# A change to a kernel

A Trainium2 kernel in raw Bass for eight cores. Each change is traced through the code before it is run; then its result is given, and at the end why.

## The inputs

From the reference program:

~~~python
D_MODEL = 1024
BATCH = 8
SEQ = 2048
DEPTH = 1
DEC_BATCH = 128
DEC_SEQ = 8
PAST_LEN = 16384
PAGE_SIZE = 128
D_A = D_MODEL
D_B = D_MODEL
K_A = 3
K_B = 31
PLE_DIM = 256
EPS = 1e-6
LN_EPS = 1e-5
SPLITS = [D_A, 2 * D_A, 3 * D_A, 4 * D_A,
          4 * D_A + D_B, 4 * D_A + 2 * D_B, 4 * D_A + 3 * D_B,
          4 * D_A + 3 * D_B + D_MODEL]
D_IN = 4 * D_A + 3 * D_B + 2 * D_MODEL
kernel_name = "hybrid_shortconv_conformer_conv_decoder_step"
def setup_inputs(seed: int = 0) -> dict:
    key = jax.random.key(seed)
    ks = jax.random.split(key, 24)
    f32 = jnp.float32
    def nrm(k, shape, scale):
        return jax.random.normal(k, shape, f32) * scale
    return {
        "x_prompt": nrm(ks[0], (BATCH, SEQ, D_MODEL), 1.0),
        "x_sample": nrm(ks[1], (DEC_BATCH, DEC_SEQ, D_MODEL), 1.0),
        "state_conv_a": nrm(ks[2], (DEPTH, DEC_BATCH, K_A - 1, D_A), 1.0),
        "state_conv_b": nrm(ks[3], (DEPTH, DEC_BATCH, K_B - 1, D_B), 0.5),
        "p_prompt": nrm(ks[4], (DEPTH, BATCH, SEQ, PLE_DIM), 1.0),
        "p_sample": nrm(ks[5], (DEPTH, DEC_BATCH, DEC_SEQ, PLE_DIM), 1.0),
        "g_mix": 1.0 + nrm(ks[6], (DEPTH, D_MODEL), 0.02),
        "w_in": nrm(ks[7], (DEPTH, D_MODEL, D_IN), D_MODEL ** -0.5),
        "w_conv_a": nrm(ks[8], (DEPTH, K_A, D_A), K_A ** -0.5),
        "w_out_a": nrm(ks[9], (DEPTH, D_A, D_MODEL), D_A ** -0.5),
        "w_conv_b": nrm(ks[10], (DEPTH, K_B, D_B), K_B ** -0.5),
        "b_conv_b": nrm(ks[11], (DEPTH, D_B), 0.02),
        "ln_g": 1.0 + nrm(ks[12], (DEPTH, D_B), 0.02),
        "ln_b": nrm(ks[13], (DEPTH, D_B), 0.02),
        "w_out_b": nrm(ks[14], (DEPTH, D_B, D_MODEL), D_B ** -0.5),
        "w_o": nrm(ks[15], (DEPTH, D_MODEL, D_MODEL), D_MODEL ** -0.5),
        "w_pe": nrm(ks[16], (DEPTH, PLE_DIM, D_MODEL), PLE_DIM ** -0.5),
        "g_ple": 1.0 + nrm(ks[17], (DEPTH, D_MODEL), 0.02),
        "w_pg": nrm(ks[18], (DEPTH, D_MODEL, D_MODEL), D_MODEL ** -0.5),
        "g_final": 1.0 + nrm(ks[19], (D_MODEL,), 0.02),
    }
~~~

## The kernel

This version passes the check below. Parts that the changes do not touch are left out, as marked.

~~~python
import collections
import contextlib
import numpy as np
import concourse.bass as bass
import concourse.mybir as mybir
from concourse.bass_utils import run_bass_kernel_spmd
F32 = mybir.dt.float32
BF16 = mybir.dt.bfloat16
AF = mybir.ActivationFunctionType
ALU = mybir.AluOpType
D = 1024
NCH = 8
# ... lines 13 to 37 left out
def unit_order():
    units = []
    for b in range(len(BLOCKS)):
        o = [("bg", 0), ("bv", 0), ("bg", 1), ("bv", 1)]
        for j in range(NCH):
            o += [("ah", j), ("ac", j), ("az", j), ("ab", j)]
# ... lines 44 to 56 left out
WCOL = dict(bg=5, bv=4, ah=2, ac=1, az=3, ab=0, ga=7, zb=6, gb=8)
# ... lines 58 to 101 left out
def x_order():
    o = []
    for b, blk in enumerate(BLOCKS):
        o += [("next", n) for n in FIRST[b]]
        o.append(("own", blk["g0"]))
        for t in range(blk["nt"]):
            if t + 1 < blk["nt"] and not (b == 0 and t == 6):
                o.append(("own", blk["g0"] + t + 1))
            if b == 0 and t == 5:
                o += [("next", 7), ("own", 7), ("next", 8)]
# ... lines 112 to 147 left out
COUNTERS = (
    ["bg", "bv", "ah", "ac", "az", "ab", "ga", "oa", "zb", "gb", "ob"]
    + ["turned", "conv", "lnsum", "proj", "turn", "emb", "gate"]
# ... lines 151 to 173 left out
def build_program():
# ... lines 175 to 199 left out
    with contextlib.ExitStack() as st:
# ... lines 201 to 274 left out
        unit_done = dict(bg=s.bg, bv=s.bv, ah=s.ah, ac=s.ac, az=s.az, ab=s.ab, ga=s.ga, oa=s.oa, zb=s.zb, gb=s.gb,
                         ob=s.ob)
        unit_out = dict(bg=s.e_bg, bv=s.e_bv, ah=s.e_ah, ac=s.sext, az=s.e_az, ab=s.e_ab, ga=s.e_ga, oa=s.e_oa,
# ... lines 278 to 317 left out
        def tensor_program(e):
# ... lines 319 to 324 left out
            def slot_free(t):
# ... lines 326 to 329 left out
                elif t - n >= NSLOT[b]:
                    ob, okind, oj = UNITS[t - NSLOT[b]]
                    pe.wait_ge(unit_out[okind], unit_count(ob, okind, oj))
                elif b == 1:
# ... lines 334 to 345 left out
            def from_u(b, kind, j, ready=None):
                t = UPOS[b, kind, j]
                w = weights(t)
                slot_free(t)
                for lo, hi in columns(0):
                    if b == 0:
                        pe.wait_ge(s.ut, 8)
                    else:
                        for n in range(lo // 128, hi // 128):
                            pe.wait_ge(s_und[n % 2], 16 * (n // 2 + 1))
                    for k in range(NCH):
                        if ready and lo == 512 and k == 3:
                            ready()
                        if ready and lo == 512 and k == 5:
                            weights(t + 1)
                        if ready and lo == 512 and k == 6:
                            slot_free(t + 1)
                        if b == 1 and lo == 512 and k == 7:
                            pe.wait_ge(s.und0, 16 * 5)
                            if NU < t <= NU + 6 * NCH:
                                emptied(t - 1)
                            if t == NU + 6 * NCH + 1:
                                pe.wait_ge(s.t1, 16)
                            for n in range(NCH):
                                mm(sf(kind, j), w[:, 128 * n:128 * n + 128], uT[:, n, NP:TM], n == 0, n == 7)
                        i = mm(pf(b, kind, j, lo, hi), w[:, 128 * k:128 * k + 128], uT[:, k, lo:hi], k == 0, k == 7)
                i.then_inc(unit_done[kind], 1)
# ... lines 373 to 382 left out
            def conv_ready(b, j):
# ... lines 384 to 392 left out
                elif j > 0:
# ... lines 394 to 398 left out
            def conv(b, j):
                v = j % 2
                at, step, extra = CONV_AT[b]
                conv_ready(b, j)
                for r in range(16):
                    for q in range(4):
                        g = 16 * q + r
                        i = mm(psf[32 * q:32 * q + 32, at + step * r:at + step * r + extra + NCOL],
                               wcv[v][0:96, 32 * g:32 * g + 32],
                               R[v][0:96, g * W + NSEQ - extra:g * W + NSEQ + NCOL], True, True, (0, 32 * q))
                i.then_inc(s.conv, 1)
# ... lines 410 to 435 left out
                    fill(6)
                turn(5)
                fill(2)
                part(0, 0, 512).then_inc(s.bg, 1)
                turn(6)
                part(1, 0, 512).then_inc(s.bv, 1)
                turn(7)
                part(0, 512, 768)
                part(1, 512, 768)
                part(0, 768, 1024).then_inc(s.bg, 1)
                part(1, 768, 1024).then_inc(s.bv, 1)
                part(2, 0, 512).then_inc(s.bg, 1)
                part(2, 512, 1024).then_inc(s.bg, 1)
                part(3, 0, 512).then_inc(s.bv, 1)
                part(3, 512, 1024).then_inc(s.bv, 1)
            def norm_sums(b):
                TQ = (NP + BLOCKS[b]["ns"]) // 4
                pe.wait_ge(s.csum, 8 * b + 8)
                pe.wait_ge(s.csumsq, 7 * b + 7)
                for q in range(4):
                    for bank, src in ((6, accs), (7, accq)):
                        i = mm(ps[32 * q:32 * q + 32, bank, 0:TQ], onesq[:], src[:, TQ * q:TQ * q + TQ], True, True,
                               (0, 32 * q))
                i.then_inc(s.lnsum, 1)
            def pair_free(b, kind, t):
                before = pair_before(b, kind, t)
                if before is not None:
                    okind, ot = before
                    if okind == "T":
                        pe.wait_ge(s.u2c, 2 * b + 2)
                    else:
                        pe.wait_ge(pair_out[okind], BLOCKS[b]["g0"] + ot + 1)
            def proj(b, t):
                pair_free(b, "A", t)
                p = pair_of(b, "A", t)
                for k in range(NCH):
                    pe.wait_ge(s.m, 8 * b + k + 1)
                    pe.wait_ge(s_wo[k], 16 * (b + 1))
                    for h in range(2):
                        i = mm(ps[:, p + h, :], mT[:, k, 128 * t:128 * t + 128], wo_t[k][:, 512 * h:512 * h + 512],
                               k == 0, k == 7)
                i.then_inc(s.proj, 1)
            def embed(b, t):
                pair_free(b, "pe", t)
                p = pair_of(b, "pe", t)
                pe.wait_ge(s.pt, 16 * (b + 1))
                for q in range(2):
                    pe.wait_ge(s_we[q], 16 * (b + 1))
                    for h in range(2):
                        i = mm(ps[:, p + h, :], pT[:, q, 128 * t:128 * t + 128], wpe_t[q][:, 512 * h:512 * h + 512],
                               q == 0, q == 1)
                i.then_inc(s.emb, 1)
            def gate(b, t):
                pair_free(b, "pg", t)
                p = pair_of(b, "pg", t)
                if t < 2:
                    pe.wait_ge(s.u2c, 2 * b + t + 1)
                else:
                    pe.wait_ge(s_u2d[t % 3], 16 * TURNS[b, t])
                closing = b == 1 and t == 8
                order = [(k, h) for h in range(2) for k in range(NCH)] if closing else \
                    [(k, h) for k in range(NCH) for h in range(2)]
                for k, h in order:
                    pe.wait_ge(s.wscaled, 8 * b + k + 1)
                    i = mm(ps[:, p + h, :], u2T[t % 3][:, k, :], wpg_t[k][:, 512 * h:512 * h + 512], k == 0, k == 7)
                    if closing and k == 7:
                        i.then_inc(s.gate, 1)
                if not closing:
                    i.then_inc(s.gate, 1)
            def turn_tile(b, t):
                pe.wait_ge(s.xbf, XBF[b, t])
                for k in range(NCH):
                    i = e.transpose(out=psb[:, pair_of(b, "T", 0) + t, 128 * k:128 * k + 128],
                                    in_=xb[t][:, 128 * k:128 * k + 128], identity=idb[:])
                i.then_inc(s.turn, 1)
            for b, blk in enumerate(BLOCKS):
                if b == 0:
                    head()
                else:
                    for j in range(2):
# ... lines 516 to 539 stand in the diff
                for kind, j in (u[1:] for u in UNITS[b * NU + 6 * NCH:(b + 1) * NU]):
                    if kind in ("oa", "ob"):
                        from_y(b, kind, j)
                    else:
                        from_u(b, kind, j)
                    if kind == "ga" and j == 0:
                        norm_sums(b)
                pe.wait_ge(s.lnv, 6 * (b + 1))
                proj(b, 0)
                pe.wait_ge(s.e_oa, 8 * b + 8)
                pe.wait_ge(s.e_gb, 8 * b + 8)
                proj(b, 1)
                pe.wait_ge(s.e_ob, 8 * b + 8)
                turn_tile(b, 0)
                for kind, t in PAIRS[b][3:]:
                    if kind == "A":
                        proj(b, t)
                    elif kind == "pe":
                        embed(b, t)
                    else:
                        gate(b, t)
                        if t == 0:
                            turn_tile(b, 1)
        def scalar_program(e):
            ac = Engine(e)
            def square_rows(kind, i, src, col, n=D, dst=junk):
                ac.wait_ge(s.squared, SQPOS[kind, i])
                e.activation(out=dst[:, 0:n], in_=src, func=AF.Square, scale=0.0625 if kind == "a" else 0.03125,
                             accum_out=ssq[:, col:col + 1]).then_inc(s.squared, 1)
            def head_tanh(j, h):
                n = 2 * j + h + 1
                ac.wait_ge(s.bg, n)
                dst = t_gate if j == 0 else t_sq
                bank = HEAD_BANK["bg", j][h]
                e.activation(out=dst[:, 512 * h:512 * h + 512], in_=ps[:, bank, :], func=AF.Tanh,
                             scale=0.5).then_inc(s.e_bg, 1)
            def glu_tanh(b, j):
                c, T = 8 * b + j, NP + BLOCKS[b]["ns"]
                ac.wait_ge(s.bg, c + 3)
                if b == 1 and j == 0:
                    ac.wait_ge(s.eadd, 7)
                ac.wait_ge(s.e_bv, c + 2)
                e.activation(out=t_gate[:, 0:T], in_=pf(b, "bg", j, 0, T), func=AF.Tanh, scale=0.5).then_inc(s.e_bg, 1)
            def conv_halo(b, j):
                c, v = 8 * b + j, j % 2
                if b == 0:
                    ac.wait_ge(s.tt, c + 1)
                    e.copy(out=halo_t[:, j, :, :], in_=tt[v][:, :, W - 2:W]).then_inc(s.vkept, 1)
                else:
                    ac.wait_ge(s.vkept, j + 1)
                    if j >= 2:
                        ac.wait_ge(s_rr[v], 192 * (c // 2))
                    else:
                        ac.wait_ge(s.proj, 8)
                    e.copy(out=tt[v][:, :, NSEQ:NSEQ + 2], in_=halo_t[:, j, :, :]).then_inc(s.vhalo, 1)
            def sample_history(j):
                v = j % 2
                ac.wait_ge(s_vh[v], 16 * (j // 2 + 1))
                ac.wait_ge(s_rr[v], 192 * ((8 + j) // 2 + 1))
                e.activation(out=R[v][0:96, :].rearrange("p (g w) -> p g w", w=W)[:, :, 0:NSEQ],
                             in_=RS[v][0:96, :].rearrange("p (g n) -> p g n", n=NSEQ), func=AF.Copy,
                             scale=2.0).then_inc(s.vhist, 1)
            def square_conv(b, j):
                c, T = 8 * b + j, NP + BLOCKS[b]["ns"]
                ac.wait_ge(s.t2, c + 1)
                if b == 1:
                    ac.wait_ge(s.csamp, j + 1)
                if j == 0:
                    dst = accq
                    if b == 0:
                        ac.wait_ge(s.ut, 8)
                    else:
                        ac.wait_ge(s.xnn, 9)
                        ac.wait_ge(s.und0, 16 * 5)
                        ac.wait_ge(s.und1, 16 * 4)
                else:
                    dst = t_sq
                    ac.wait_ge(s.csumsq, 7 * b + j - 1)
                    ac.wait_ge(s.e_bv, 4)
                    if b == 1:
# ... lines 620 to 661 left out
            def merge_gate(b, kind, j):
# ... lines 663 to 665 left out
                    dst = tmp[0]
                    if j == 0:
                        ac.wait_ge(s.e_bv, 8 * b + 10)
                    else:
                        ac.wait_ge(s.e_oa, 8 * b + j)
                else:
                    dst = tmp[closing_tmp(kind, j)]
                    p = CLOSING.index((kind, j))
                    if p == 0:
                        ac.wait_ge(s.e_oa, 8 * b + 3)
                    elif p < 4:
                        ac.wait_ge(s.yb, 8 * b + [0, 7, 8, 6][p])
                    else:
                        okind, oj = CLOSING[p - 4]
                        ac.wait_ge(s.e_oa if okind == "ga" else s.m, 8 * b + oj + 1)
                e.activation(out=dst[:, 0:T], in_=pf(b, kind, j, 0, T), func=AF.Tanh, scale=0.5).then_inc(
                    unit_out[kind], 1)
            def norm_gate(b, j):
                c, T = 8 * b + j, NP + BLOCKS[b]["ns"]
                ac.wait_ge(s.zb, c + 1)
                if j == 0:
                    ac.wait_ge(s.sext, 8 * b + 8)
                elif j < 3:
                    ac.wait_ge(s.ya, 8 * b + 8)
                else:
                    ac.wait_ge(s.yb, 8 * b + j - 2)
                e.activation(out=tmp[1 + j % 3][:, 0:T], in_=pf(b, "zb", j, 0, T), func=AF.Silu).then_inc(s.e_zb, 1)
            def norm_silu(b, j):
                T, tx = NP + BLOCKS[b]["ns"], tmp[5 - j % 2]
                ac.wait_ge(s.nadd, 8 * b + j + 1)
                e.activation(out=tx[:, 0:T], in_=tx[:, 0:T], func=AF.Silu, scale=vcol(V_LNG, j),
                             bias=vcol(V_LNB, j)).then_inc(s.ynorm, 1)
            def scale_gate_rows(b, k):
                ac.wait_ge(s_wp[k], 16 * (b + 1))
                e.activation(out=wpg_t[k], in_=wpg_t[k], func=AF.Copy, scale=vcol(V_GPLE, k)).then_inc(s.wscaled, 1)
            def rows_bf16(b, t):
                g = BLOCKS[b]["g0"] + t
                ac.wait_ge(s.hres, g + 1)
                if t in (2, 3):
                    ac.wait_ge(s.turn, 2 * b + t - 1)
                elif t > 3:
                    ac.wait_ge(s_u2d[(t - 2) % 3], 16 * TURNS[b, t - 2])
                e.copy(out=xb[t % 2], in_=Abuf[t % 3]).then_inc(s.xbf, 1)
            def gate_tanh(b, t, h=None):
                g, p = BLOCKS[b]["g0"] + t, pair_of(b, "pg", t)
                lo, hi = (0, D) if h is None else (512 * h, 512 * h + 512)
                ac.wait_ge(s.gate, g + 1 + (h or 0))
                ac.wait_ge(s.ars, g + 1)
                if t >= 3:
                    ac.wait_ge(s.yout, g - 2)
                else:
                    ac.wait_ge(s.m, 8 * b + 8)
                e.activation(out=Bbuf[t % 3][:, lo:hi], in_=psf[:, 512 * p + lo:512 * p + hi], func=AF.Tanh,
                             scale=rsd[:, COL_A + g:COL_A + g + 1]).then_inc(s.gtanh, 1)
            def next_squares(n, ahead=False):
                k, there = x_slot("next", n)
                ac.wait_ge(s_xs[k], there)
                square_rows("n", n, xs[k], COL_N + n, dst=xb[1] if ahead else junk)
            def row_root(g):
                ac.wait_ge(s.squared, SQPOS["b", g] + 1)
                if g == 16:
                    ac.wait_ge(s.zero, 2)
                e.activation(out=rsd[:, COL_B + g:COL_B + g + 1], in_=ssq[:, COL_B + g:COL_B + g + 1], func=AF.Sqrt,
                             bias=epsc[:, 0:1]).then_inc(s.broot, 1)
            e.dma_start(out=identf, in_=ident_d).then_inc(s.identf, 16)
            ac.wait_ge(s.zero, 1)
            e.activation(out=ssq[:, 63:64], in_=epsc[:, 0:1], func=AF.Square)
            for t in range(8):
                ac.wait_ge(s_xh[t], 16)
                square_rows("h", t, cbuf[:, t, 0:D], COL_HEAD + t)
            head_tanh(0, 0)
            head_tanh(0, 1)
            head_tanh(1, 0)
            head_tanh(1, 1)
            for b, blk in enumerate(BLOCKS):
                nt, g0 = blk["nt"], blk["g0"]
                if b == 1:
                    glu_tanh(b, 0)
                    conv_halo(b, 0)
                    glu_tanh(b, 1)
# ... lines 746 to 753 stand in the diff
                        conv_halo(b, j)
                    if b == 0 and j == 1:
                        square_conv(b, 0)
# ... lines 757 to 762 stand in the diff
                    if b == 1 and j > 0:
                        square_conv(b, j)
                    if j + 2 < NCH:
                        glu_tanh(b, j + 2)
                        if b == 1:
# ... lines 768 to 774 stand in the diff
                merge_gate(b, "ga", 0)
                norm_gate(b, 0)
                norm_gate(b, 1)
                merge_gate(b, "ga", 1)
                norm_silu(b, 0)
                norm_gate(b, 2)
                norm_silu(b, 1)
                merge_gate(b, "ga", 2)
                norm_silu(b, 2)
                for j in range(3, NCH):
                    norm_gate(b, j)
                    norm_silu(b, j)
                for j in range(NCH):
                    if j >= 3:
                        merge_gate(b, "ga", j)
                    merge_gate(b, "gb", j)
                    if j >= 4:
                        scale_gate_rows(b, 2 * j - 8)
                        scale_gate_rows(b, 2 * j - 7)
                for n in FIRST[b]:
                    next_squares(n, True)
                def row_squares(t):
                    ac.wait_ge(s.eadd, g0 + t + 1)
                    square_rows("b", g0 + t, Bbuf[t % 3], COL_B + g0 + t)
                def own_squares(t):
                    square_rows("a", g0 + t, Abuf[t % 3], COL_A + g0 + t)
                rows_bf16(b, 0)
                if b == 0:
                    own_squares(0)
                    rows_bf16(b, 1)
                    next_squares(2)
                    for t in range(1, 5):
                        gate_tanh(b, t - 1)
                        own_squares(t)
                        next_squares(t + 2)
                        rows_bf16(b, t + 1)
                        row_squares(t - 1)
                    gate_tanh(b, 4)
                    own_squares(5)
                    next_squares(7)
                    rows_bf16(b, 6)
                    row_squares(4)
                    next_squares(8)
                    rows_bf16(b, 7)
                    gate_tanh(b, 5)
                    own_squares(6)
                    own_squares(7)
                    gate_tanh(b, 6)
                    row_squares(5)
                    gate_tanh(b, 7)
                    row_squares(6)
                    row_squares(7)
                    continue
                for t in range(nt):
                    if t > 0:
                        gate_tanh(b, t - 1)
                    if t + 1 == nt:
                        ac.wait_ge(s.hres, g0 + nt)
                    own_squares(t)
                    if t + 2 < nt:
                        rows_bf16(b, t + 1)
                    if t + 1 == nt:
                        gate_tanh(b, t, 0)
                        gate_tanh(b, t, 1)
                    if t > 0:
                        row_squares(t - 1)
                t = nt - 1
                if b == 1:
                    row_root(g0 + t - 1)
                    for h in range(2):
                        ac.wait_ge(s.eadd, g0 + nt + h)
                        square_rows("b", g0 + t + h, Bbuf[t % 3][:, 512 * h:512 * h + 512], COL_B + g0 + t + h, 512)
                    row_root(g0 + t)
                    ac.wait_ge(s.yout, g0 + nt + 1)
                    e.dma_start(out=y_d[NTOK - 128:NTOK, 512:1024], in_=ybuf[t % 3][:, 512:1024]).then_inc(s.yh1, 16)
        def vector_program(e):
            dv = Engine(e)
            def head_value(j, h):
                n = 2 * j + h + 1
                dv.wait_ge(s.bv, n)
# ... lines 855 to 912 left out
            def short_gate(b, j):
                c, T = 8 * b + j, NP + BLOCKS[b]["ns"]
                dv.wait_ge(s.ab, c + 1)
                dv.wait_ge(s.e_az, c + 1)
                i = e.tensor_tensor(out=t_z[:, 0:NP], in0=pf(b, "ab", j, 0, NP), in1=t_z[:, 0:NP], op=ALU.mult)
                if b == 1:
                    i = e.tensor_tensor(out=t_z[:, NP:T], in0=sf("ab", j), in1=t_z[:, NP:T], op=ALU.mult)
                i.then_inc(s.e_ab, 1)
            def taps(b, j, ks):
# ... lines 922 to 925 left out
                for k in ks:
# ... lines 927 to 930 left out
                    elif c > 0:
# ... lines 932 to 947 left out
            def conv_out(b, j):
                c = 8 * b + j
                dv.wait_ge(s.conv, c + 1)
                if c > 0:
                    dv.wait_ge(s.t2, c)
                zv = t_Z[:, 0:NP].rearrange("p (h b r c) -> p b r h c", h=NPH, b=2, r=16)
                at, step, extra = CONV_AT[b]
                cp = psf[:, at:at + 16 * step].rearrange("p (r n) -> p r n", n=step)
                for n in range(2):
                    o = extra + 32 * n
                    i = e.transpose(out=zv[:, n], in_=cp[:, :, o:o + 32].rearrange("p r (h c) -> p r h c", c=2))
                if b == 1:
                    if j > 0:
                        dv.wait_ge(s.csamp, j)
                    else:
                        dv.wait_ge(s.gate, 8)
                        dv.wait_ge(s.squared, SQPOS["b", 7] + 1)
                    i = e.transpose(out=Zs[:, 0:512].rearrange("p (h r c) -> p r h c", h=16, r=16),
                                    in_=cp[:, :, 0:32].rearrange("p r (h c) -> p r h c", c=2))
                i.then_inc(s.t1, 1)
            def conv_turn(b, j):
                c = 8 * b + j
                dv.wait_ge(s.t1, c + 1)
                if b == 1:
                    dv.wait_ge(s.proj, 8)
                    for i in range(3):
                        dv.wait_ge(s_yd[i], 16 * stores_before(1, i))
                e.transpose(out=cbuf[:, j, 0:NP], in_=t_Z[:, 0:NP]).then_inc(s.t2, 1)
# ... lines 976 to 1064 left out
            def last_rows_bf16():
                g, p = 16, pair_of(1, "A", 8)
                k, there = x_slot("own", g)
# ... lines 1068 to 1076 left out
            def residual(b, t):
                g, p = BLOCKS[b]["g0"] + t, pair_of(b, "A", t)
                k, there = x_slot("own", g)
# ... lines 1080 to 1092 left out
                dv.wait_ge(s.gtanh, g + 1 + (h or 0))
                e.scalar_tensor_tensor(out=B[:, lo:hi], in0=B[:, lo:hi], scalar=1.0,
                                       in1=psf[:, 512 * p + lo:512 * p + hi], op0=ALU.add,
                                       op1=ALU.mult).then_inc(s.emul, 1)
            def embedded(b, t, h=None):
                g = BLOCKS[b]["g0"] + t
                A, B = Abuf[t % 3], Bbuf[t % 3]
                lo, hi = (0, D) if h is None else (512 * h, 512 * h + 512)
                dv.wait_ge(s.emul, g + 1 + (h or 0))
                e.scalar_tensor_tensor(out=B[:, lo:hi], in0=B[:, lo:hi], scalar=0.5, in1=A[:, lo:hi], op0=ALU.mult,
                                       op1=ALU.add).then_inc(s.eadd, 1)
            def row_reciprocal(g):
                dv.wait_ge(s.broot, g - 14)
                e.reciprocal(out=rsd[:, COL_B + g:COL_B + g + 1], in_=rsd[:, COL_B + g:COL_B + g + 1]).then_inc(s.brs, 1)
            def out_rows(b, t, h=None):
                g = BLOCKS[b]["g0"] + t
                lo, hi = (0, D) if h is None else (512 * h, 512 * h + 512)
                dv.wait_ge(s.brs, g + 1)
                dv.wait_ge(s.gfin, 16 * (b + 1))
                before = stores_before(b, t)
                if before > 0:
                    dv.wait_ge(s_yd[t % 3], 16 * before)
                if t < 3:
                    dv.wait_ge(s.ob, 8 * b + 8)
                e.scalar_tensor_tensor(out=ybuf[t % 3][:, lo:hi], in0=Bbuf[t % 3][:, lo:hi],
                                       scalar=rsd[:, COL_B + g:COL_B + g + 1], in1=gfin[:, lo:hi], op0=ALU.mult,
                                       op1=ALU.mult).then_inc(s.yout, 1)
            def next_rows(n):
                k, there = x_slot("next", n)
                dv.wait_ge(s.nrs, n + 1)
                dv.wait_ge(s.gmix, 16)
                dv.wait_ge(s_xs[k], there)
                if n >= 2:
                    dv.wait_ge(s_und[n % 2], 16 * (n // 2))
                else:
                    dv.wait_ge(s.nadd, 8)
                e.scalar_tensor_tensor(out=xn[n % 2], in0=xs[k], scalar=rsd[:, COL_N + n:COL_N + n + 1], in1=gmixb,
                                       op0=ALU.mult, op1=ALU.mult).then_inc(s.xnn, 1)
            e.memset(mhalf[:], -0.5)
            e.memset(epsc[:], EPS)
            e.memset(Zv[:, 0:512], 0.0).then_inc(s.zero, 1)
            e.memset(onesq[:], 1.0 / D)
            e.memset(halo_s[:], 0.0)
            for v in range(2):
                e.memset(tt[v][:, :, 0:NSEQ + 2], 0.0)
            dv.wait_ge(s.identf, 16)
            e.tensor_copy(out=idb[:], in_=identf).then_inc(s.ident, 1)
            dv.wait_ge(s.vecs, 16)
            e.tensor_scalar(out=vecs[:, V_B2:V_B2 + 8], in0=vecs[:, V_B2:V_B2 + 8], scalar1=2.0, scalar2=None,
                            op0=ALU.mult).then_inc(s.init, 1)
            def head_scale(t):
                dv.wait_ge(s_xh[t], 16)
                dv.wait_ge(s.hrs, t + 1)
                if t >= 4:
                    dv.wait_ge(s.turned, t - 3)
                e.tensor_scalar(out=xh[t % 4], in0=cbuf[:, t, 0:D], scalar1=rsd[:, COL_HEAD + t:COL_HEAD + t + 1],
                                scalar2=None, op0=ALU.mult).then_inc(s.xn, 1)
            def head_turned(t):
                dv.wait_ge(s.turned, t + 1)
                e.tensor_tensor(
                    out=uT[:, :, 128 * t:128 * t + 128],
                    in0=psb[:, 6 + t % 2, :].rearrange("p (k t) -> p k t", t=128),
                    in1=vecs[:, V_GMIX:V_GMIX + 8].unsqueeze(2).to_broadcast([128, NCH, 128]),
                    op=ALU.mult).then_inc(s.ut, 1)
            head_scale(0)
            head_scale(1)
            for t in range(8):
                head_turned(t)
                if t + 2 < 8:
                    head_scale(t + 2)
            head_value(0, 0)
            head_value(0, 1)
            by_phases(0, 0)
            head_value(1, 0)
            head_value(1, 1)
            by_phases(0, 1)
            for b, blk in enumerate(BLOCKS):
                nt, g0 = blk["nt"], blk["g0"]
                if b == 1:
                    for j in range(2):
# ... lines 1173 to 1186 stand in the diff
                        sample_conv_out(7)
                    taps(b, j, [0, 1])
                    if b == 1 and j == 7:
# ... lines 1190 to 1199 stand in the diff
                    short_out(b, j)
# ... lines 1201 to 1206 stand in the diff
                        norm_sums(b, j)
                    if j + 2 < NCH:
                        glu_value(b, j + 2)
                        by_phases(b, j + 2)
                norm_factors(b)
                merged(b, "oa", 0)
                norm(b, 0)
                norm(b, 1)
                if b == 1:
                    merged(b, "oa", 1)
                norm_out(b, 0)
                if b == 0:
                    merged(b, "oa", 1)
                norm(b, 2)
                norm_out(b, 1)
                merged(b, "oa", 2)
                for j in range(2, NCH):
                    if j + 1 < NCH:
                        norm(b, j + 1)
                    norm_out(b, j)
                for j in range(NCH):
                    if j >= 3:
                        merged(b, "oa", j)
                    merged(b, "ob", j)
                for n in FIRST[b][:1]:
                    next_rows(n)
                residual(b, 0)
                for n in FIRST[b][1:]:
                    next_rows(n)
                tile_turned(b, 0)
                residual(b, 1)
                tile_turned(b, 1)
                if b == 0:
                    next_rows(2)
                    for t in range(1, 5):
                        gated(b, t - 1)
                        residual(b, t + 1)
                        embedded(b, t - 1)
                        next_rows(t + 2)
                        out_rows(b, t - 1)
                    gated(b, 4)
                    residual(b, 6)
                    embedded(b, 4)
                    next_rows(7)
                    residual(b, 7)
                    out_rows(b, 4)
                    next_rows(8)
                    gated(b, 5)
                    embedded(b, 5)
                    gated(b, 6)
                    embedded(b, 6)
                    out_rows(b, 5)
                    gated(b, 7)
                    embedded(b, 7)
                    out_rows(b, 6)
                    out_rows(b, 7)
                    continue
                for t in range(1, nt - 1):
                    gated(b, t - 1)
                    if t + 2 < nt:
                        residual(b, t + 1)
                    else:
                        last_rows_bf16()
                    embedded(b, t - 1)
                    if t + 2 == nt:
                        residual(b, t + 1)
                    out_rows(b, t - 1)
                gated(b, nt - 2)
                embedded(b, nt - 2)
                t = nt - 1
                if b == 1:
                    for h in range(2):
                        gated(b, t, h)
                        embedded(b, t, h)
                    row_reciprocal(g0 + t - 1)
                    out_rows(b, t - 1)
                    c0 = COL_B + g0 + t
                    dv.wait_ge(s.squared, SQPOS["b", g0 + nt] + 1)
                    e.tensor_tensor(out=ssq[:, c0:c0 + 1], in0=ssq[:, c0:c0 + 1], in1=ssq[:, c0 + 1:c0 + 2],
                                    op=ALU.add).then_inc(s.zero, 1)
# ... lines 1287 to 1289 left out
        def gpsimd_program(e):
# ... lines 1291 to 1308 left out
            def conv_weight(b, j):
                c, v = 8 * b + j, j % 2
                if j >= 2:
                    po.wait_ge(s.conv, c - 1)
                elif b == 1:
                    po.wait_ge(s.proj, 8)
                e.dma_start(out=wcv[v][0:96, :], in_=w_cv[j, :, :]).then_inc(s_cw[v], 16)
            def sample_history(j):
                v = j % 2
                if j >= 2:
                    po.wait_ge(s.vhist, j - 1)
                else:
                    po.wait_ge(s.proj, 8)
                e.dma_start(out=RS[v][0:96, :], in_=sb_d[j, :, :]).then_inc(s_vh[v], 16)
# ... lines 1323 to 1348 left out
            def resident(b, n):
                po.wait_ge(s.conv, 8 * b + 8)
# ... lines 1351 to 1354 left out
                elif n < 16:
# ... lines 1356 to 1372 left out
            for b, blk in enumerate(BLOCKS):
                nt, g0, n0 = blk["nt"], blk["g0"], b * NU
                nres = 0
                for t in range(n0, n0 + NU):
# ... lines 1377 to 1390 left out
                    if kind == "ah" and 0 < j < 7:
                        conv_weight(b, j + 1)
                        if b == 1:
                            sample_history(j + 1)
# ... lines 1395 to 1402 left out
                if b == 0:
# ... lines 1404 to 1413 left out
                    sample_history(0)
                    inv_root("b", 6, COL_B + 6, s.brs)
                    conv_weight(1, 1)
                    sample_history(1)
# ... lines 1418 to 1423 left out
        def sync_program(e):
# ... lines 1425 to 1428 left out
            def x_load(i):
                what, n = XORDER[i]
                k = i % NXS
                if i >= NXS:
                    owhat, on = XORDER[i - NXS]
                    if owhat == "own":
# ... lines 1435 to 1445 left out
            def shifted(b, j):
# ... lines 1447 to 1452 left out
                if j >= 2:
                    sp.wait_ge(s.conv, c - 1)
                elif b == 1:
# ... lines 1456 to 1640 left out
~~~

## The check

Each version is built for the chip and then run in the instruction-level simulator with its race detector on. The run must end, and the outputs must be finite and agree with the reference within bounds. A version can fail by a data race, a semaphore race, a deadlock, NaN or inf, wrong values, a read of memory that it has not written, or a refusal by the build. The simulator fills memory that was never written with NaN and refuses most reads of bytes that still belong to an earlier tile.

## Change 1, to the kernel above

~~~diff
--- before.py
+++ after.py
@@ -516,24 +516,28 @@
                         from_u(b, "bg", j)
                         from_u(b, "bv", j)
                 for j in range(NCH):
-                    after_ah = j if b == 1 and j > 0 or 1 < j < 7 else 0 if b == 0 and j == 1 else None
+                    after_ah = j if (b == 1 and j > 0 or j > 1) and j < 7 else 0 if b == 0 and j == 1 else None
                     own = lambda: conv_ready(b, j)
                     if after_ah is None:
                         from_u(b, "ah", j)
                     else:
                         from_u(b, "ah", j, lambda: conv_ready(b, after_ah))
                         conv(b, after_ah)
-                    if (b, j) == (0, 7):
+                    if j == 7:
                         from_u(b, "ac", j, own)
                         conv(b, 7)
                     else:
                         from_u(b, "ac", j)
-                    if (b, j) in ((1, 0), (0, 1)):
+                    if (b, j) == (0, 1):
                         from_u(b, "az", j, own)
                         conv(b, j)
                     else:
                         from_u(b, "az", j)
-                    from_u(b, "ab", j)
+                    if (b, j) == (1, 0):
+                        from_u(b, "ab", j, own)
+                        conv(b, j)
+                    else:
+                        from_u(b, "ab", j)
                     if j + 2 < NCH:
                         from_u(b, "bg", j + 2)
                         from_u(b, "bv", j + 2)
@@ -746,8 +750,8 @@
                     conv_halo(b, 1)
                 for j in range(NCH):
                     short_in(b, j)
-                    if b == 1 and j == 0:
-                        sample_history(0)
+                    if b == 1 and j == 7:
+                        sample_history(7)
                     if b == 0 and j < 2:
                         conv_halo(b, j)
                     elif b == 0 and j + 1 < NCH:
@@ -757,6 +761,8 @@
                     if b == 0 and 1 < j < 7:
                         square_conv(b, j)
                     short_shift(b, j)
+                    if b == 1 and j == 0:
+                        sample_history(0)
                     short_gate(b, j)
                     if b == 0 and j in (1, 7):
                         square_conv(b, j)
@@ -768,7 +774,7 @@
                             if j == 0:
                                 square_conv(b, 0)
                             conv_halo(b, j + 2)
-                    if b == 1 and j + 1 < NCH:
+                    if b == 1 and j < 6:
                         sample_history(j + 1)
                     if b == 0 and j == 6:
                         conv_halo(b, 7)
@@ -1173,14 +1179,14 @@
                         glu_value(b, j)
                         by_phases(b, j)
                 for j in range(NCH):
-                    if b == 1 and j > 0 or 1 < j < 7:
+                    if (b == 1 and j > 0 or j > 1) and j < 7:
                         conv_out(b, j)
                         conv_turn(b, j)
                     elif j == 1:
                         conv_out(b, 0)
                         conv_turn(b, 0)
                     short_in(b, j)
-                    if b == 0 and j == 7:
+                    if j == 7:
                         conv_out(b, j)
                         conv_turn(b, j)
                     if b == 1 and j == 7:
@@ -1190,10 +1196,10 @@
                         norm_sums(b, 7)
                     if b == 0 and j > 0:
                         norm_sums(b, j - (j == 1))
-                    if (b, j) in ((1, 0), (0, 1)):
+                    if (b, j) == (0, 1):
                         conv_out(b, j)
                         conv_turn(b, j)
-                    elif b == 1 and j < 7:
+                    elif b == 1 and 0 < j < 7:
                         sample_conv_out(j)
                     taps(b, j, [2])
                     short_gate(b, j)
@@ -1201,6 +1207,8 @@
                     if b == 0 and j == 1:
                         norm_sums(b, 1)
                     if b == 1 and j == 0:
+                        conv_out(1, 0)
+                        conv_turn(1, 0)
                         sample_conv_out(0)
                         norm_sums(b, 0)
                     if b == 1 and 0 < j < 7:
~~~

### Trace

1. Hunks in order.
 - Tensor, `after_ah`: for `b == 1` the mid-`ah` convolutions shrink from j=1..7 to j=1..6. Block 0 stays 2..6, plus conv 0 in `ah` 1.
 - Tensor, `if j == 7`: conv(1,7) moves from after `ah` 7 to after `ac` 7.
 - Tensor, `az`/`ab`: conv(1,0) moves from after `az` 0 to after `ab` 0, with its `conv_ready` inside `ab` 0. Touches the conv PSUM area, `R[0]`, `wcv[0]`, `s.conv`.
 - Scalar: `sample_history(7)` moves from the end of j=6 to after `short_in(1,7)`; `sample_history(0)` moves from after `short_in` to after `short_shift`. Touches `R`, `RS`, `s.vhist`.
 - Vector: `conv_out`/`conv_turn` of (1,7) go after `short_in(1,7)`; those of (1,0) go after `short_out(1,0)`. Touches `t_Z`, `Zs`, `cbuf`, `s.t1`, `s.t2`.

2. Is each convolution still issued once, and in order? Block 0, j=1: the first clause is false, so `after_ah` is 0; j=2..6 give j; j=7 gives None, then `ac`. Conv 1 follows `az` 1. Order is 0,1,2..7, as before. Block 1: j=0 gives None and conv 0 after `ab` 0; j=1..6 convolve after `ah` j; j=7 after `ac` 7. Order is 0..7, so `s.conv` reaches 9..16 in the order that `conv_out`'s `dv.wait_ge(s.conv, c + 1)` assumes.

3. Vector's order. Block 1: j=0 skips the first branch and `elif j == 1`, and runs the added calls after `short_out`. j=1..6 take the first branch. j=7 takes `if j == 7`. `elif j == 1` cannot fire for b=1, since j=1 takes the first branch. For block 0, j=1 runs conv_out 0 there and conv_out 1 under `(b, j) == (0, 1)`. `sample_conv_out` runs for 0 (after the turn), 1..6 (the `0 < j < 7` arm) and 7. Eight in order, once each.

4. Scalar's histories: 0 in j=0, then `if b == 1 and j < 6` gives 1..6, then 7 in j=7. `s.vhist` counts 1..8 in order. GpSimd's `po.wait_ge(s.vhist, j - 1)` for j=7 asks for 6, which is met by history 5 at the end of j=4, before 7 is needed.

5. Deadlock at j=0? PE in `ab` 0 reaches `conv_ready(1,0)` at k=3 of the columns from 512. That presumably needs history 0. Scalar issues it after `short_shift(1,0)` and before its `short_gate`.
 History 0 waits for `s_vh[0]` at 16 and `s_rr[0]` at 192*5 = 960, the loads for (1,0), whose phases Vector made before the loop. `short_shift` can depend on units `ah` and `ac`, already finished by PE before `ab`. No edge to `ab` 0 is printed in that path.

6. A later PE wait in `ab` 0: `slot_free(t + 1)` for `bg` 2. With two slots (the bodies are partly left out) it names `az` 0, released by Scalar's gate on `az` 0, which comes after history 0. `emptied(t - 1)` at k=7 also concerns `az` 0. But Vector's `short_gate(1,0)` waits `s.ab` 9 and `s.e_az`; it comes before `conv_out(1,0)` now. `ab` 0 increments `s.ab` before conv 0 is issued, so Vector passes `short_gate` and reaches `conv_out`. This closes.

7. After conv 0: `bg` 2 and `bv` 2 need `az` 0 and `ab` 0 emptied. `ab` 0 is emptied by `short_gate`, ahead of the conv work on Vector. Scalar then does `glu_tanh(1,2)`: `s.bg` at 13 (block 0's eight units give 10, plus three) and `s.e_bv` at 12. It is met once `bg` 2 runs. Then `square_conv(1,0)` waits `s.t2` 9 and `s.csamp` 1: both come from Vector's new block, before `glu_value(1,2)`.
 Could `norm_sums(1,0)` on Vector wait for that square? Its body is left out; even so Scalar's chain to it needs only `bg` 2 and Vector work already issued. No cycle.

8. GpSimd and sync: `conv_weight(1,2)` waits `s.conv` at 9, which is conv(1,0), issued from the stream position of `ah` 1. PE, while still in `ab` 0, needs only the weights of `bg` 2, which precede `ah` 1 in `unit_order`. `shifted(1,2)` waits the same 9 on sync; conv 0 does not need those rows. Closes as far as printed.

9. Deadlock at j=7? PE runs `ah` 7 without a ready hook, so `s.ah` completes. Then `ac` 7 stops at k=3 for conv 7's readiness, which includes history 7. Scalar reaches history 7 after `short_in(1,7)`. If Scalar's `short_in` waited for `ac`, this would be a cycle. Its body is left out. The output semaphores are `e_ah` for `ah` and `sext` for `ac`, and Vector has its own `short_in`, which fits a Scalar copy of `ah` and a Vector product with `ac`. No printed line makes the Scalar one need `ac`. This is an open but unlikely risk.

10. `ah` 7 itself needs `az` 6 and `ab` 6 out. Scalar's gate 6 and Vector's `short_gate(1,6)` do not depend on history 7. `conv_weight(1,7)` waits `s.conv` at 14, that is conv 5, long issued. Vector in j=7 now runs `short_in` first, which needs `ac` 7, then `conv_out` waits 16. PE issues conv 7 right after `ac` 7, without Vector's work of j=7. Closes.

11. The tail of j=7: Vector's `norm_sums(1,7)` may wait for `square_conv(1,7)`, which Scalar runs after its `short_gate(7)`, so after `az` 7. PE's `az` 7 follows conv 7 and needs `ah` 7 and `ac` 7 emptied: Scalar `short_in` and Vector `short_in`, both earlier. `square_conv(1,7)` asks `csumsq` at 7+6 = 13, reached by `norm_sums(1,6)` at the end of j=6. No cycle.

12. `resident(1, n)` waits `s.conv` 16. A call in GpSimd's stream before the weights of `az` 7 would block `weights(t + 1)` inside `ac` 7. The call site is left out; block 0 already places conv 7 in `ac` 7, with `resident(0, n)` waiting 8 for conv 7, so equal stream positions give no block. The printed lines do not separate the blocks here.

13. Data hazards. `conv_out(1,0)` writes `t_Z` after `dv.wait_ge(s.t2, c)` at 8, and `Zs` after `s.gate` 8 and `s.squared`. `conv_turn` waits `s.t1` at 9. The Trainium skill's Vector page says DRAIN does not make a same-engine read-after-write safe, so `sample_conv_out(0)`, now directly behind `conv_turn`, matters: its read of what `conv_out` wrote to `Zs` is covered by the `s.t1` wait that `conv_turn` made on this queue. `norm_sums(1,0)` followed `sample_conv_out(0)` before too; its waits are left out.

14. `conv_out(1,7)` waits `s.csamp` 7, given by `sample_conv_out(6)` in j=6, before overwriting `Zs`. `sample_history(7)` writes `R[1]` only after `s_rr[1]` at 192*8, whose refill `shifted` holds behind conv 5. The move delays the write only.

15. PSUM: conv(1,7) is later, yet still ahead of the units after 6*NCH, and the reuse guard `if t == NU + 6 * NCH + 1: pe.wait_ge(s.t1, 16)` counts the moved `conv_out`. Conv 0 being later only delays a write whose readiness test moved with it. Per the Trainium skill's PSUM page a bank clash needs concurrent access; while a block's convolutions run, the conv banks are read only by `conv_out`, with `s.conv` ahead of it.

16. Weighing: counts, order and printed waits all agree across engines. The riskiest new access is PE's stop in `ac` 7 on history 7, behind Scalar's `short_in(1,7)`; it closes if that waits only on `s.ah`, which `from_u(b, "ah", j)` without a hook supplies. Deadlock is the residual risk; a pass is forecast.

Verdict before the run: it passes the check (chance of passing: 80 in 100).

### Result

The version passed the check. It also gave the right result on a Trainium2 chip.

## Why change 1 passed

A near version deadlocked:

~~~text
DeadlockException: Deadlock detected!
simulate(): machine quiescent with 5 timeline(s) still parked — deadlock:
  Core 0: DVE waits for an instruction of its own.
  Core 0: DVE is stuck at I-7495 (EventSemaphore, just before kernel.py:984): s_t1 (Sem148) is 8 and must be >= 9. DVE I-7515 (StreamTranspose, kernel.py:971) would add 1, but comes 20 instructions after this wait, on the same engine; 7 more instructions would add to it.
  Core 0: PL is stuck at I-8600 (EventSemaphore, just before kernel.py:1306): s_bg (Sem100) is 12 and must be >= 13. PE I-3023 (Matmult, kernel.py:322) would add 1, but comes 9 instructions after I-3014, where PE is stuck; 5 more instructions would add to it.
[cut]
~~~

From that version to this one:

~~~diff
--- before.py
+++ after.py
@@ -1200,5 +1200,5 @@
                         conv_out(b, j)
                         conv_turn(b, j)
-                    elif b == 1 and j < 7:
+                    elif b == 1 and 0 < j < 7:
                         sample_conv_out(j)
                     taps(b, j, [2])
~~~

The place that could most easily have broken is Vector's order in block 1 at j=0. The change moves `conv_out` and `conv_turn` of (1,0) behind `short_out(b, j)`. `sample_conv_out(0)` must then run only after them, since `s.t1` passes 8 only through `conv_out`'s `.then_inc(s.t1, 1)`.

The line that keeps it right is `elif b == 1 and 0 < j < 7:`. It skips j=0, so the only `sample_conv_out(0)` left is the one after `conv_turn(1, 0)`.

The near version has `elif b == 1 and j < 7:`. With the first arm narrowed to `(b, j) == (0, 1)`, j=0 falls into this arm and makes an extra call before `conv_out(1, 0)`. The message matches: DVE waits for `s_t1` at 9 while it is 8, and the StreamTranspose that would add 1 comes 20 instructions later on the same engine. An in-order queue cannot reach it. The Pool wait on `s_bg` at 13 is likely a consequence: it needs a Matmult 9 instructions behind the point where PE is stuck.

The deciding rule is the one that the message reports with "DVE waits for an instruction of its own": a wait must not precede, on its own in-order engine, the increment it needs. The Trainium skill calls VectorE's queue strict FIFO. The given result reports a correct run on a Trainium2 chip.

The trace in hindsight. Step 3 decided it: it counted `sample_conv_out` "for 0 (after the turn), 1..6 (the `0 < j < 7` arm) and 7", which is what separates the two versions. It did not say that the old arm would also have caught j=0.



Step 9 guessed that Scalar's `short_in` does not wait for `ac`; the run ending settles that no cycle arose there. Step 12 left the call site of `resident` open; the run settles that too. Steps 5 to 8, 11 and 13 also rest partly on left-out bodies.

To carry over. When a call is moved out of an if/elif chain by narrowing the first arm, check which later arm now catches the freed case, and whether a call there waits for an increment that its own engine issues further on.
